# A change to a kernel

A Trainium2 kernel in Tile for eight cores. Each change is traced through the code before it is run; then its result is given, and at the end why.

## The inputs

From the reference program:

~~~python
D_MODEL = 2048
BATCH = 1
SEQ = 256
DEPTH = 2
SB_HEADS = 8
SB_HEAD_DIM = 128
SB_WIDTH = SB_HEADS * SB_HEAD_DIM
SB_BLOCK = 128
RW_HEAD_DIM = 64
RW_WIDTH = D_MODEL - SB_WIDTH
RW_HEADS = RW_WIDTH // RW_HEAD_DIM
RW_DECAY_LORA = 64
RW_AAA_LORA = 64
RW_GATE_LORA = 160
RW_LORA = RW_DECAY_LORA + RW_AAA_LORA + RW_GATE_LORA
RW_SHIFTED = 3 * RW_WIDTH + RW_LORA
EVEN_IN = 3 * SB_WIDTH + RW_SHIFTED
RW_GN_EPS = 64e-5
GLA_HEADS = 4
GLA_KEY = D_MODEL // 2
GLA_VAL = D_MODEL
GLA_DK = GLA_KEY // GLA_HEADS
GLA_DV = GLA_VAL // GLA_HEADS
GLA_GATE_RANK = 16
GLA_TAU = 16.0
GLA_CHUNK = 64
ODD_IN = 2 * GLA_KEY + 2 * GLA_VAL + GLA_GATE_RANK
D_FF = 5632
CONV_W = 3
N_EVEN = (DEPTH + 1) // 2
N_ODD = DEPTH // 2
DN_ALPHA = (2 * DEPTH) ** 0.25
DN_BETA = (8 * DEPTH) ** -0.25
LN_EPS = 1e-5
kernel_name = "hybrid_stickbreak_rwkv7_gla_convffn_deepnorm"
~~~

The reference program's inputs, by name, type and shape, before any split over the cores:

~~~text
x: bfloat16 [1, 256, 2048]
even_w_in: bfloat16 [1, 2048, 6432]
even_shift_mu: bfloat16 [1, 3360]
rw_w0: bfloat16 [1, 1024]
rw_w2: bfloat16 [1, 64, 1024]
rw_a0: bfloat16 [1, 1024]
rw_a2: bfloat16 [1, 64, 1024]
rw_g2: bfloat16 [1, 160, 1024]
rw_k_k: bfloat16 [1, 1024]
rw_k_a: bfloat16 [1, 1024]
rw_r_k: bfloat16 [1, 16, 64]
rw_gn_g: bfloat16 [1, 1024]
rw_gn_b: bfloat16 [1, 1024]
even_w_out: bfloat16 [1, 2048, 2048]
odd_w_in: bfloat16 [1, 2048, 6160]
gla_gate_w2: bfloat16 [1, 16, 1024]
gla_gate_b: bfloat16 [1, 1024]
gla_r_b: bfloat16 [1, 2048]
gla_gn_g: bfloat16 [1, 2048]
gla_gn_b: bfloat16 [1, 2048]
odd_w_out: bfloat16 [1, 2048, 2048]
ln_mix_g: bfloat16 [2, 2048]
ln_mix_b: bfloat16 [2, 2048]
ln_ffn_g: bfloat16 [2, 2048]
ln_ffn_b: bfloat16 [2, 2048]
ffn_w_up: bfloat16 [2, 2048, 11264]
ffn_conv_w: bfloat16 [2, 3, 5632]
ffn_conv_b: bfloat16 [2, 5632]
ffn_w_down: bfloat16 [2, 5632, 2048]
~~~

## The kernel

This version passes the check below. Parts that the changes do not touch are left out, as marked.

~~~python
import math
import ml_dtypes
import numpy as np
import concourse.bass as bass
from concourse import mybir
AF = mybir.ActivationFunctionType
ALU = mybir.AluOpType
BF = mybir.dt.bfloat16
F32 = mybir.dt.float32
T = 128
D = 2048
GROUPS = [list(range(8))]
ALPHA = 4 ** 0.25
LAM = math.exp(-0.5)
LNEXP = "natural_log_exp_and_others"
CORES = ("core_a", "core_b", "hbm")
def input_shard_spec():
    row = (None, CORES)
    return {
        "rw_w0": row, "rw_a0": row, "rw_k_k": row, "rw_k_a": row, "rw_gn_g": row, "rw_gn_b": row,
        "rw_r_k": (None, CORES, None),
        "rw_w2": (None, None, CORES), "rw_a2": (None, None, CORES), "rw_g2": (None, None, CORES),
        "odd_w_out": (None, CORES, None),
        "gla_r_b": row, "gla_gn_g": row, "gla_gn_b": row,
        "ffn_conv_w": (None, None, CORES), "ffn_conv_b": row,
        "ffn_w_down": (None, CORES, None),
    }
def _constants():
    i = np.arange(128)[:, None]
    t = np.arange(128)[None, :]
    ident = (i == t).astype(np.float32)
    strict = (i < t).astype(np.float32)
    incl = (i <= t).astype(np.float32)
    mask4 = np.concatenate([strict, incl, strict, incl], 1)
    levels = []
    for lv in range(1, 8):
        w = 1 << lv
        levels.append(((i // w == t // w) & (i % w < w // 2) & (t % w >= w // 2)).astype(np.float32))
    tri = (i >= t).astype(np.float32)
    ones = np.ones((128, 128), np.float32)
    neg = np.concatenate([np.zeros((128, 128), np.float32), np.where(i < t, 0.0, -1e30)], 1)
    bd = (i // 64 == t // 64).astype(np.float32)
    first = [ident]
    grp = (i // 8 == t // 8) / 2048
    second = [mask4, *levels, tri, ones, neg, bd, bd / 64, ident - bd / 64, grp]
    cat = lambda parts: np.concatenate(parts, 1).astype(ml_dtypes.bfloat16)
    return cat(first), cat(second)
def kernel(tc, ins, outs):
    nc = tc.nc
    V, A, P = nc.vector, nc.scalar, nc.gpsimd
    out = outs[0]
    pid = nc.sync.partition_id()
    head = nc.sync.snap(pid // 2)
    from contextlib import ExitStack
    with ExitStack() as es:
        wp = es.enter_context(tc.sbuf_pool(name="weights", bufs=1))
        sp = es.enter_context(tc.sbuf_pool(name="acts", bufs=1))
        ps = es.enter_context(tc.psum_pool(name="psum", bufs=1))
        def acc():
            return ps.tile([128, 512], F32, name="acc", tag="acc", bufs=4)
        def mx(dt=F32):
            return ps.tile([128, 512 if dt == F32 else 1024], dt, name="mx" if dt == F32 else "mxb", tag="mx", bufs=4)
        def st(shape, dt=F32, name="t", bufs=1, tag=None):
            return sp.tile(shape, dt, name=name, tag=tag or name, bufs=bufs)
        paced = []
        def load(dst, src):
            ins_ = nc.sync.dma_start(out=dst, in_=src)
            if len(paced) >= 3:
                tc.add_manual_dep(ins_.ins, paced[-3].ins.name,
                                  mybir.DependencyInfo(mybir.DependencyClass.Sync, mybir.DependencyReason.DATA),
                                  reason="pace weight loads")
            paced.append(ins_)
            return ins_
        A.preload_act_table_set(LNEXP)
        c1, c2 = _constants()
        c1d, c2d = nc.inline_tensor(c1, name="cst_a"), nc.inline_tensor(c2, name="cst_b")
        selv = np.zeros((8, 8, 128), np.float32)
        for c in range(8):
            for r in range(8):
                selv[c, r, :] = (1.0 / 512) if r // 2 == c // 2 else 0.0
        seld = nc.inline_tensor(selv, name="cst_sel")
        ident = sp.tile([128, 128], BF, name="ident")
        cst = sp.tile([128, c2.shape[1]], BF, name="cst")
        sel = sp.tile([8, 128], F32, name="sel")
        x = ins["x"]
        xtok, xown = [], []
        load(ident[:], c1d[:, :])
        for j in range(2):
            xt = st([128, D], BF, f"big{j}")
            load(xt[:], x[0, j * T:(j + 1) * T, :])
            xtok.append(xt)
        for j in range(2):
            xo = st([128, 256], BF, f"xo{j}")
            nc.sync.dma_start(out=xo[:], in_=x[0, bass.ds(pid * 16 + j * T, 16), :].rearrange("t (g f) -> (t g) f", g=8))
            xown.append(xo)
        mu = ins["even_shift_mu"]
        NR1, NR2 = 16, 64
        rows1 = sp.tile([NR1, 128], BF, name="rows1")
        rows2 = sp.tile([NR2, 128], BF, name="rows2")
# ... lines 100 to 102 left out
        at = [0, 0]
        def rowload(key, n, src, width=128, q=None, late=True):
            tile_ = rows2 if late else rows1
            a0 = at[late]
            (q or (nc.gpsimd if late else nc.scalar)).dma_start(out=tile_[a0:a0 + n, 0:width], in_=src)
            col[key] = (late, a0)
            at[late] += n
        rowload("mu_rkv", 3, mu[0, 0:3072].rearrange("(j n) -> j n", j=3)[:, bass.ds(pid * 128, 128)], q=nc.sync, late=False)
        rowload("mu_l", 2, mu[0, 3072:3328].rearrange("(j n) -> j n", j=2), late=False)
        rowload("mu_l2", 1, mu[0:1, 3328:3360], 32, late=False)
        for key in ("rw_w0", "rw_a0", "rw_k_k", "rw_k_a", "rw_gn_g", "rw_gn_b"):
            rowload(key, 1, ins[key][0:1, :], late=False)
        rowload("rw_r_k", 1, ins["rw_r_k"][0:1].rearrange("o h n -> o (h n)"), late=False)
        rowload("gate_b", 2, ins["gla_gate_b"][0, bass.ds(head * 256, 256)].rearrange("(n p) -> n p", p=128), q=nc.sync)
        for key in ("gla_r_b", "gla_gn_g", "gla_gn_b"):
            rowload(key, 2, ins[key][0].rearrange("(n p) -> n p", p=128))
        for l in range(2):
            for w in range(3):
                rowload(("cw", l, w), 5, ins["ffn_conv_w"][l, w, 0:640].rearrange("(n p) -> n p", p=128))
            rowload(("cb", l), 5, ins["ffn_conv_b"][l, 0:640].rearrange("(n p) -> n p", p=128))
        rowload("cwr", 6, ins["ffn_conv_w"][:, :, 640:704].rearrange("l w p -> (l w) p"), 64)
        rowload("cbr", 2, ins["ffn_conv_b"][:, 640:704], 64)
        lnrows = sp.tile([128, 128], BF, name="lnrows")
        gtok = {}
        for i, key in enumerate(("ln_mix_g", "ln_ffn_g", "ln_mix_b", "ln_ffn_b")):
            nc.gpsimd.dma_start(out=lnrows[i * 32:i * 32 + 32, :], in_=ins[key][:, :].rearrange("l (a p) -> (l a) p", p=128))
            gtok[key] = sp.tile([128, 2, 256], BF, name=f"tok_{key}")
            for t in range(4):
                nc.gpsimd.dma_start(out=gtok[key][8 * t:8 * t + 8], in_=ins[key][:, :].rearrange("l (g f) -> g l f", g=8))
        assert at[0] <= NR1 and at[1] <= NR2, at
        wi = ins["even_w_in"]
        def kload(dst, src):
            src = src.rearrange("(a p) n -> p a n", p=128)
            a = dst.shape[1]
            step = max(1, min(a, 1536 // dst.shape[2]))
            for i in range(0, a, step):
                e = min(a, i + step)
                load(dst[:, i:e], src[:, i:e])
        w_l = wp.tile([128, 16, 288], BF, name="w_l", tag="ga")
        w_g = [wp.tile([128, 2, 16, 128], BF, name=f"w_g{i}", tag=f"g{i}") for i in range(3)]
        w_rkv = [w_g[0][:, 0], w_g[0][:, 1], w_g[1][:, 0]]
        w_qkv = [w_g[1][:, 1], w_g[2][:, 0], w_g[2][:, 1]]
        for hh in range(2):
            kload(w_l[:, hh * 8:hh * 8 + 8], wi[0, hh * 1024:hh * 1024 + 1024, 6144:6432])
        w2p = sp.tile([128, 128], BF, name="w2p")
        a2p = sp.tile([128, 128], BF, name="a2p")
        g2p = sp.tile([128, 2, 128], BF, name="g2p")
        V.memset(w2p[:], 0.0)
        V.memset(a2p[:], 0.0)
        V.memset(g2p[:], 0.0)
        nc.gpsimd.dma_start(out=w2p[0:64, :], in_=ins["rw_w2"][0])
        nc.gpsimd.dma_start(out=a2p[64:128, :], in_=ins["rw_a2"][0])
        nc.gpsimd.dma_start(out=g2p[:, 0, :], in_=ins["rw_g2"][0, 0:128, :])
        nc.gpsimd.dma_start(out=g2p[0:32, 1, :], in_=ins["rw_g2"][0, 128:160, :])
        for i in (1, 0, 2):
            for hh in range(2):
                kload(w_rkv[i][:, hh * 8:hh * 8 + 8], wi[0, hh * 1024:hh * 1024 + 1024, bass.ds(pid * 128 + (3072 + i * 1024), 128)])
            if i == 1:
                load(cst[:], c2d[:, :])
        for i in range(3):
            for hh in range(2):
                kload(w_qkv[i][:, hh * 8:hh * 8 + 8], wi[0, hh * 1024:hh * 1024 + 1024, bass.ds(pid * 128 + i * 1024, 128)])
        w_out = []
        up = []
        mixw = []
        def mix_columns(layer):
            for q in range(4):
                V.tensor_copy(mixw[layer][:, q * 4:q * 4 + 4, :].rearrange("p k (g c) -> p k g c", g=2),
                              up[layer][q][:].rearrange("p k (g c) -> p k g c", g=2)[:, :, :, 640:704])
        down = []
        def load_out(name, layer):
            w = wp.tile([128, 2, D], BF, name=f"w_out{layer}", tag="out")
            for a in range(2):
                src = ins[name][0, a * 128:a * 128 + 128, :] if layer else ins[name][0, bass.ds(pid * 128 + a * 1024, 128), :]
                load(w[:, a, :], src)
            w_out.append(w)
        def load_ffn(layer):
            tiles = []
            for q in range(4):
                u = wp.tile([128, 4, 1408], BF, name=f"up{layer}_{q}", tag=f"up{q}")
                for g in range(2):
                    kload(u[:, :, g * 704:g * 704 + 704],
                          ins["ffn_w_up"][layer, q * 512:q * 512 + 512, bass.ds(pid * 704 + g * 5632, 704)])
                tiles.append(u)
            up.append(tiles)
            mw = wp.tile([128, 16, 128], BF, name=f"mixw{layer}", tag="mixw")
            mixw.append(mw)
            dn = wp.tile([128, 6, D], BF, name=f"down{layer}", tag="down")
            for q in range(5):
                load(dn[:, q, :], ins["ffn_w_down"][layer, q * 128:q * 128 + 128, :])
            P.memset(dn[64:128, 5, :], 0.0)
            load(dn[0:64, 5, :], ins["ffn_w_down"][layer, 640:704, :])
            down.append(dn)
        load_out("even_w_out", 0)
        load_ffn(0)
        wo = ins["odd_w_in"]
        o_dg = wp.tile([128, 16, 16], BF, name="o_dg")
        load(o_dg[:], wo[0, :, 4096:4112].rearrange("(a p) n -> p a n", p=128))
        gw2 = sp.tile([16, 256], BF, name="gw2")
        load(gw2[:], ins["gla_gate_w2"][0, :, bass.ds(head * 256, 256)])
        load(sel[:], seld[bass.ds(pid, 1)].rearrange("a r f -> (a r) f"))
        o_q = wp.tile([128, 16, 256], BF, name="o_q", tag="ga")
        o_k = wp.tile([128, 16, 256], BF, name="o_k", tag="g0")
        o_v = wp.tile([128, 16, 256], BF, name="o_v", tag="g1")
        o_r = wp.tile([128, 16, 256], BF, name="o_r", tag="g2")
        for w, off in ((o_q, head * 256), (o_k, head * 256 + 1024), (o_v, pid * 256 + 2048), (o_r, pid * 256 + 4112)):
            for hh in range(2):
                kload(w[:, hh * 8:hh * 8 + 8], wo[0, hh * 1024:hh * 1024 + 1024, bass.ds(off, 256)])
        load_out("odd_w_out", 1)
        load_ffn(1)
        c = {}
        off = 0
        for key, n in (("mask4", 512), ("lv", 896), ("tri", 128), ("ones", 128), ("neg", 256), ("bd", 128), ("bd64", 128), ("cen", 128), ("grp", 128)):
            c[key] = cst[:, off:off + n]
            off += n
        onef = sp.tile([128, T], F32, name="onef")
        V.memset(onef[:], 1.0)
        reset = sp.tile([128, 256], F32, name="reset")
# ... lines 221 to 223 left out
        eps = sp.tile([128, 3], F32, name="eps")
# ... lines 225 to 229 left out
        def transpose_x(j):
            for half in range(2):
                pt = mx(BF)
                for k in range(8):
                    nc.tensor.transpose(pt[:, k * 128:k * 128 + 128], xtok[j][:, (half * 8 + k) * 128:(half * 8 + k) * 128 + 128], ident[:])
                for e in range(2):
                    dst = xT[j][:, half * 8 + e * 4:half * 8 + e * 4 + 4, :]
                    src = pt[:, e * 512:e * 512 + 512].rearrange("p (k t) -> p k t", k=4)
                    if e == 0:
                        V.tensor_copy(dst, src)
                    else:
                        A.copy(dst, src)
        transpose_x(0)
        prms = [sp.tile([128, n], F32, name=f"prm{n}") for n in (NR1, NR2)]
        prm = prms[0]
        lnp = sp.tile([128, 128], F32, name="lnp")
        def load_params(late):
            n = (NR1, NR2)[late]
            pt = mx(BF)
            nc.tensor.transpose(pt[:, 0:n], (rows1, rows2)[late][:], ident[0:n, 0:n])
            V.tensor_copy(prms[late][:], pt[:, 0:n])
            if late:
                pl = mx(BF)
                nc.tensor.transpose(pl[:, 0:128], lnrows[:], ident[:])
                V.tensor_scalar(lnp[:, 0:64], pl[:, 0:64], math.sqrt(2.0), None, op0=ALU.mult)
                V.tensor_copy(lnp[:, 64:128], pl[:, 64:128])
                for t in gtok.values():
                    P.tensor_copy(t[32:64], t[0:32])
                    P.tensor_copy(t[64:128], t[0:64])
        load_params(0)
        transpose_x(1)
        def pc(key, i=0):
            late, a0 = col[key]
            return prms[late][:, a0 + i:a0 + i + 1]
        identf = sp.tile([128, 128], F32, name="identf")
        V.tensor_copy(identf[:], ident[:])
        grp = sp.tile([128, 128], F32, name="grp")
        V.tensor_copy(grp[:], c["grp"])
        onem = sp.tile([128, 6], F32, name="onem")
        V.tensor_scalar(onem[:], prm[:, 0:6], -1.0, 1.0, op0=ALU.mult, op1=ALU.add)
        onek = sp.tile([128, 1], F32, name="onek")
        V.tensor_scalar(onek[:], pc("rw_k_a"), -1.0, 1.0, op0=ALU.mult, op1=ALU.add)
        spent = [0.0]
        done = set()
        def mm(o, lhsT, rhs, start=True, stop=True):
            spent[0] += math.prod(rhs.shape[1:]) * (0.5e-3 if rhs.dtype == BF else 2e-3)
            nc.tensor.matmul(o, lhsT, rhs, start=start, stop=stop)
        def flip(o, in_):
            spent[0] += 0.066
            nc.tensor.transpose(o, in_, ident[:])
        def proj(o, w, rhs, n=16):
            for k in range(n):
                mm(o, w(k), rhs(k), k == 0, k == n - 1)
        def allgather(j, dst, src, pattern):
            with tc.collective(replica_groups=GROUPS, shared_outs=[dst], sems=1, stream=f"s{j}") as cc:
                (recv,) = cc.sems
                inc = cc.remote_dma_broadcast_einops(dst, src, remote_sem=recv, repeat=pattern)
                cc.wait_inc(recv, inc, acquire=[dst])
        def lnexp(dst, src, scale, bias, pre=1.0):
            A.activation(dst, src, AF.Ln, bias=bias, scale=pre)
            A.activation(dst, dst, AF.Exp, scale=scale)
        ubt = st([128, 6, 2 + 2 * T], BF, "ub", tag="gb")
        ub = [ubt[:, i] for i in range(6)]
        V.memset(ubt[:, :, 0:1], 0.0)
        cin = [st([128, 3, T], F32, f"cin{j}") for j in range(2)]
        for j in range(2):
            P.memset(cin[j][:], 0.0)
        vtp = [st([128, 2, 128], BF, f"vtp{j}") for j in range(2)]
        utp = [st([128, 2, 128], BF, f"utp{j}") for j in range(2)]
        for j in range(2):
            P.memset(vtp[j][:], 0.0)
            P.memset(utp[j][:], 0.0)
        stBD = sp.tile([128, 128], BF, name="stBD")
        P.memset(stBD[:], 0.0)
        sbk = sp.tile([128, 2 * T], BF, name="sbk")
        sbv = sp.tile([128, 2, 128], BF, name="sbv")
        oloc = [st([128, 2, T], BF, f"oloc{j}") for j in range(2)]
        RW = [{} for _ in range(2)]
        def shifted(j, i, ps_ap, dst, npart=128):
            t0 = j * T
            done.add(f"sh{i}{j}")
            A.copy(ub[i][0:npart, 1 + t0:1 + t0 + T], ps_ap)
            um = st([128, T], F32, f"um{j}", bufs=2)
            A.activation(um[0:npart], ps_ap, AF.Identity, scale=onem[0:npart, i:i + 1])
            V.scalar_tensor_tensor(dst, ub[i][0:npart, t0:t0 + T], prm[0:npart, i:i + 1], um[0:npart], op0=ALU.mult, op1=ALU.add)
        def even_rw_in(j):
            R = RW[j]
            xs = lambda k: xT[j][:, k, :]
            lx = st([128, 3, T], F32, f"lx{j}")
            for i, (a, b) in enumerate(((0, 128), (128, 256), (256, 288))):
                p = acc()
                n = b - a
                proj(p[0:n, 0:T], lambda k: w_l[:, k, a:b], xs)
                shifted(j, 3 + i, p[0:n, 0:T], lx[0:n, i, :], n)
                yield 0.0
            ci = cin[j]
            V.tensor_scalar(ci[0:64, 0, :], lx[0:64, 0, :], -2.0, 40.0, op0=ALU.mult, op1=ALU.min)
            V.tensor_scalar(ci[:, 1, :], lx[:, 1, :], -1.0, 40.0, op0=ALU.mult, op1=ALU.min)
            V.tensor_scalar(ci[0:32, 2, :], lx[0:32, 2, :], -1.0, 40.0, op0=ALU.mult, op1=ALU.min)
            th = st([128, T], BF, f"th{j}")
            V.tensor_copy(th[64:128, :], lx[64:128, 0, :])
# ... lines 331 to 336 left out
            for key, i in (("k", 1), ("r", 0), ("v", 2)):
                yield ("at", {"k": 15.8, "r": 20.5, "v": 23.5}[key])
                if j:
                    yield ("wait", f"sh{i}0")
                p = acc()
                proj(p[:, 0:T], lambda k: w_rkv[i][:, k, :], xs)
# ... lines 343 to 366 left out
                EP, EN = R["EP"], R["EN"]
                AR = st([128, 2, T], BF, f"ar{j}")
# ... lines 369 to 373 left out
                PM = st([128, 2, 4, T], BF, f"pm{j}")
# ... lines 375 to 409 left out
        def decay(j, th, sgb):
            R = RW[j]
# ... lines 412 to 424 left out
            S = st([128, 1 + T], F32, f"cs{j}")
# ... lines 426 to 430 left out
            EP = st([128, 1 + T], F32, f"ep{j}")
            A.activation(EP[:], S[:], AF.Exp, scale=-LAM, bias=bias[:, 0:1])
            EN = st([128, T], F32, f"en{j}", tag=f"grs{j}")
# ... lines 434 to 439 left out
        def rw_inverse(j):
            yield ("wait", f"tri{j}")
            R = RW[j]
            LT = R["PM"][:, :, 0, :]
            lv = c["lv"].rearrange("p (l t) -> p l t", l=7)
            ct = lambda l: st([128, 2, T], BF, "ct", bufs=2)
            def level_mask(l):
                C = ct(l)
                V.tensor_tensor(C[:], LT, lv[:, l:l + 1, :].to_broadcast([128, 2, T]), op=ALU.mult)
                return C
            TT = st([128, 2, T], BF, "tt", bufs=3)
# ... lines 451 to 453 left out
            CT = level_mask(1)
# ... lines 455 to 459 left out
            for l in range(1, 7):
# ... lines 461 to 466 left out
                X = st([128, 2, T], BF, "xx", bufs=2)
# ... lines 468 to 483 left out
                TT = TT2
                CT = CTn
            R["TT"] = TT
            done.add(f"inv{j}")
        def rw_out(j):
            yield ("wait", f"rwin{j}")
            R = RW[j]
            PM, AR = R["PM"], R["AR"]
            if j == 1:
                yield ("wait", "out0")
                rw_state()
            yield 0.6
# ... lines 496 to 500 left out
            Z = st([128, 128], BF, f"z{j}")
            V.tensor_copy(Z[:], pz[:, 0:128])
            yield ("wait", f"inv{j}")
            yield 0.55
            pu = mx()
# ... lines 506 to 540 left out
        def rw_state():
            for h in range(2):
                q = slice(64 * h, 64 * h + 64)
                V.tensor_scalar(stBD[q, q], RW[0]["pst"][q, q], RW[1]["em"][q, :], None, op0=ALU.mult)
        def sb_block(j):
# ... lines 546 to 556 left out
            if j == 1:
                yield ("wait", "sbkv0")
            pv = acc()
            proj(pv[:, 0:T], xs, lambda k: w_qkv[2][:, k, :])
            V.tensor_copy(sbv[:, j, :], pv[:, 0:T])
            done.add(f"sbkv{j}")
            W = (j + 1) * T
# ... lines 564 to 578 left out
            if j == 1:
                mm(pf[:, 0:T], c["tri"], s_[:, 0:T], True, False)
                mm(pf[:, 0:T], c["ones"], s_[:, T:2 * T], False, True)
                mm(pf[:, T:2 * T], c["tri"], s_[:, T:2 * T])
            else:
                mm(pf[:, 0:T], c["tri"], s_[:, 0:T])
            V.tensor_tensor(z[:, 0:W], z[:, 0:W], pf[:, 0:W], op=ALU.subtract)
# ... lines 586 to 593 left out
        def scatter_sum(j, src):
            dst = st([128, 256], BF, f"rsd{j}", tag=f"sgb{j}")
            with tc.collective(replica_groups=GROUPS, shared_outs=[dst[:]], shared_ins=[src], sems=1, stream=f"s{j}") as cc:
                (recv,) = cc.sems
                inc = cc.remote_dma_broadcast_einops(dst[:], src, remote_sem=recv, op=ALU.add, sizes=dict(t=16, g=8),
                                                     reduce="R (S t) (g f) -> S (t g) f")
                cc.wait_inc(recv, inc, acquire=[dst[:]], acquire_for_writing=[src])
            return dst
        def token_proj(j, lhs, rhs, n, last_lat=0.0):
            src = st([128, D], BF, f"rsrc{j}", tag=f"xT{j}")
            for h in range(2):
                pair = [acc(), acc()]
                for k in range(n):
                    if k == n - 1 and h == 0:
                        yield last_lat
                    for e in range(2):
                        s = 2 * h + e
                        mm(pair[e][:], lhs(k), rhs(k)[:, s * 512:s * 512 + 512], k == 0, k == n - 1)
                for e in range(2):
                    s = 2 * h + e
                    (A.copy if e else V.tensor_copy)(src[:, s * 512:s * 512 + 512], pair[e][:])
                yield 0.0
            return scatter_sum(j, src[:])
        def stats(j, z, key):
            zb = st([128, 2, 2, T], BF, f"zb{j}")
            V.tensor_copy(zb[:, :, 0, :], z[:])
            A.activation(zb[:, :, 1, :], z[:], AF.Square)
            yield 1.0
            p = mx()
            for n in range(2):
                mm(p[0:1, 0:256], c["ones"][:, 0:1], zb[:, n].rearrange("p a t -> p (a t)"), n == 0, n == 1)
            s1 = st([1, 256], F32, f"s1{j}", tag=f"var{j}")
            V.tensor_copy(s1[:], p[0:1, 0:256])
            s8 = st([8, 256], F32, f"s8{j}")
            allgather(j, s8[:], s1[:], "R p f -> S (R p) f")
            return s8
        I32 = mybir.dt.int32
        def normalize(j, z, s8, weights):
            pm = mx()
            mm(pm[:, 0:1], s8[:, 0:T], weights[:, 0:1])
            mm(pm[:, 1:2], s8[:, T:2 * T], weights[:, 0:1])
            w = st([128, 8], F32, f"nw{j}")
            V.tensor_copy(w[:, 0:2], pm[:, 0:2])
            V.scalar_tensor_tensor(w[:, 2:3], w[:, 0:1], w[:, 0:1], w[:, 1:2], op0=ALU.mult, op1=ALU.subtract)
            V.tensor_scalar(w[:, 2:3], w[:, 2:3], 0.0, -1e-5, op0=ALU.min, op1=ALU.add)
            V.tensor_scalar(w[:, 3:4].bitcast(I32), w[:, 2:3].bitcast(I32), -0.5, float(0x5F3759DF - 0x40000000), op0=ALU.mult, op1=ALU.add)
            V.tensor_scalar(w[:, 4:5], w[:, 2:3], 0.5, None, op0=ALU.mult)
            for _ in range(2):
                V.scalar_tensor_tensor(w[:, 5:6], w[:, 3:4], w[:, 3:4], w[:, 4:5], op0=ALU.mult, op1=ALU.mult)
                V.tensor_scalar(w[:, 3:4], w[:, 5:6], 1.5, w[:, 3:4], op0=ALU.add, op1=ALU.mult)
            yield 2.6
            pb = mx()
            mm(pb[:, 0:T], w[:, 0:1].to_broadcast([128, 128]), identf[:])
            mm(pb[:, T:2 * T], w[:, 3:4].to_broadcast([128, 128]), identf[:])
            zc = st([128, 2, T], F32, f"zc{j}", tag=f"zb{j}")
            V.tensor_tensor(zc[:], z[:], pb[:, 0:T].unsqueeze(1).to_broadcast([128, 2, T]), op=ALU.subtract)
            V.tensor_tensor(zc[:], zc[:], pb[:, T:2 * T].unsqueeze(1).to_broadcast([128, 2, T]), op=ALU.mult)
            return zc
        def layernorm(j, part, which, layer, last=False):
            z = st([128, 256], F32, f"tz{j}", tag=f"lnz{j}")
            sm = st([128, 2], F32, f"tsm{j}")
            V.scalar_tensor_tensor(z[:], hf[j][:], ALPHA, part[:], op0=ALU.mult, op1=ALU.add, accum_out=sm[:, 0:1])
            zq = st([128, 256], F32, f"tq{j}", tag=f"zb{j}")
            A.activation(zq[:], z[:], AF.Square, accum_out=sm[:, 1:2])
            yield 1.1
            pm = mx()
            mm(pm[:, 0:2], grp[:], sm[:])
            mean = pm[:, 0:1]
            w = st([128, 8], F32, f"tw{j}")
            nv, y, t, rs, nm = (w[:, i:i + 1] for i in range(5))
            V.tensor_scalar(nv, mean, mean, pm[:, 1:2], op0=ALU.mult, op1=ALU.subtract)
            V.tensor_scalar(nv, nv, 0.0, -1e-5, op0=ALU.min, op1=ALU.add)
            V.tensor_scalar(y.bitcast(I32), nv.bitcast(I32), -0.5, float(0x5F3759DF - 0x40000000 - 0x400000), op0=ALU.mult, op1=ALU.add)
            for _ in range(2):
                V.scalar_tensor_tensor(t, y, y, nv, op0=ALU.mult, op1=ALU.mult)
                V.tensor_scalar(y, t, 1.5, y, op0=ALU.add, op1=ALU.mult)
            if last:
                zn = st([128, 256], F32, f"tq{j}", tag=f"zb{j}")
                V.tensor_scalar(zn[:], z[:], mean, y, op0=ALU.subtract, op1=ALU.mult)
                V.tensor_tensor(zn[:], zn[:], lastg[0][:], op=ALU.mult)
                ft = st([128, 256], BF, f"ft{j}", tag=f"zn{j}")
                V.tensor_tensor(ft[:], zn[:], gtok[f"ln_{which}_b"][:, layer, :], op=ALU.add)
                return gather(j, ft[:])
            zn = st([128, 256], BF, f"zn{j}")
            V.tensor_scalar(zn[:], z[:], mean, y, op0=ALU.subtract, op1=ALU.mult)
            yield 2.7
            pt = mx(BF)
            for n in range(2):
                flip(pt[:, n * 128:n * 128 + 128], zn[:, n * 128:n * 128 + 128])
            at = (0 if which == "mix" else 32) + layer * 16
            gain, shift = (lnp[:, o:o + 16].unsqueeze(1).to_broadcast([128, 16, 16]) for o in (at, at + 64))
            hg = st([128, 16, 16], F32, f"hg{j}", tag=f"zb{j}")
            V.tensor_tensor(hg[:].rearrange("p t (g n) -> p t g n", n=2), pt[:, 0:256].rearrange("p (n t g) -> p t g n", n=2, g=8),
                            gain.rearrange("p t (g n) -> p t g n", n=2), op=ALU.mult)
            hb = st([128, 16, 16], BF, f"hb{j}")
            V.tensor_tensor(hb[:], hg[:], shift, op=ALU.add)
            g = gather(j, hb[:].rearrange("p t a -> p (t a)"))
            V.tensor_scalar(rs, y, math.sqrt(2.0), None, op0=ALU.mult)
            V.tensor_scalar(nm, mean, rs, -1.0, op0=ALU.mult, op1=ALU.mult)
            h = st([128, 256], F32, f"hf{j}")
            A.activation(h[:], z[:], AF.Identity, scale=rs, bias=nm)
            V.tensor_tensor(h[:], h[:], gtok[f"ln_{which}_g"][:, layer, :], op=ALU.mult)
            V.tensor_tensor(h[:], h[:], gtok[f"ln_{which}_b"][:, layer, :], op=ALU.add)
            hf[j] = h
            return g
        def gather(j, src):
            dst = st([128, 8, 256], BF, f"big{j}", bufs=1)
            allgather(j, dst[:], src, "R p f -> S p R f")
            return dst
        def tokens(g):
            v = g[:].rearrange("p r (t a) -> p a (r t)", a=16)
            return lambda k: v[:, k]
        def out_proj(j, layer):
            return (yield from token_proj(j, lambda a: oloc[j][:, a, :], lambda a: w_out[layer][:, a, :], 2))
        gbs = []
        def ffn(j, layer, g):
            hs = tokens(g)
            if not gbs:
                gbs.append(st([128, 6, 2 + 2 * T], BF, "gb"))
                V.memset(gbs[0][:, :, 0:2], 0.0)
            gb = gbs[0]
            t0 = j * T
            hid = st([128, 6, T], BF, f"hid{j}", tag=f"pm{j}")
            P.memset(hid[64:128, 5, :], 0.0)
            if j == 0:
                mix_columns(layer)
            else:
                yield ("wait", f"conv{layer}0")
            for i in (0, 5, 1, 2, 3, 4):
                yield 0.0
                p = acc()
                m = 128 if i < 5 else 64
                if i < 5:
                    proj(p[:, 0:T], lambda k: up[layer][k // 4][:, k % 4, i * 128:i * 128 + 128], hs)
                    proj(p[:, T:2 * T], lambda k: up[layer][k // 4][:, k % 4, 704 + i * 128:704 + i * 128 + 128], hs)
                    cw = [pc(("cw", layer, w), i) for w in range(3)]
                    cb = pc(("cb", layer), i)
                else:
                    proj(p[:, 0:T], lambda k: mixw[layer][:, k, :], hs)
                    cw = [pc("cwr", layer * 3 + w) for w in range(3)]
                    cb = pc("cbr", layer)
                q = slice(0, m)
                u = p[q, T:2 * T]
                if i == 5:
                    ux = st([64, T], F32, f"ux{j}", bufs=2, tag=f"um{j}")
                    A.copy(ux[:], p[64:128, 0:T])
                    u = ux[:]
                A.copy(gb[q, i, 2 + t0:2 + t0 + T], p[q, 0:T])
                ct = st([128, T], F32, f"cv{j}", bufs=2, tag=f"um{j}")
                A.activation(ct[q], p[q, 0:T], AF.Identity, scale=cw[2][q], bias=cb[q])
                V.scalar_tensor_tensor(ct[q], gb[q, i, 1 + t0:1 + t0 + T], cw[1][q], ct[q], op0=ALU.mult, op1=ALU.add)
                V.scalar_tensor_tensor(ct[q], gb[q, i, t0:t0 + T], cw[0][q], ct[q], op0=ALU.mult, op1=ALU.add)
                A.activation(ct[q], ct[q], AF.Gelu)
                V.tensor_tensor(hid[q, i, :], ct[q], u, op=ALU.mult)
            done.add(f"conv{layer}{j}")
            order = (5, 0, 1, 2, 3, 4)
            return (yield from token_proj(j, lambda k: hid[:, order[k], :], lambda k: down[layer][:, order[k], :], 6, 0.3))
        attT = [st([128, T], BF, f"attT{j}") for j in range(2)]
        for j in range(2):
            P.memset(attT[j][:], 0.0)
        gst = sp.tile([128, 2, 256], BF, name="gst")
        def gla(j, g):
            hs = tokens(g)
            pd = acc()
            proj(pd[0:16, 0:T], lambda k: o_dg[:, k, :], hs)
            dg = st([16, T], BF, f"dg{j}")
            V.tensor_copy(dg[:], pd[0:16, 0:T])
# ... lines 761 to 765 left out
            for n in range(2):
                V.tensor_scalar(la[:, n, :], pg[:, n * T:n * T + T], pc("gate_b", n), None, op0=ALU.add)
            lt = st([128, 2, T], F32, f"lt{j}", tag=f"cin{j}")
            A.preload_act_table_set(LNEXP)
            A.activation(lt[:], la[:], AF.Abs)
            A.activation(lt[:], lt[:], AF.Exp, scale=-1.0)
            A.activation(lt[:], lt[:], AF.Ln, bias=1.0)
            V.scalar_tensor_tensor(la[:], la[:], 0.0, lt[:], op0=ALU.min, op1=ALU.subtract)
            b = st([128, 2, T], F32, f"gb_{j}", tag=f"sw{j}")
            V.tensor_tensor_scan(b[:].rearrange("p n t -> p (n t)"), reset[:], la[:].rearrange("p n t -> p (n t)"), 0.0, op0=ALU.mult, op1=ALU.add)
            ep = st([128, 2, T], F32, f"gep{j}", tag=f"pm{j}")
            en = st([128, 2, T], F32, f"gen{j}", tag=f"zb{j}")
            A.activation(ep[:], b[:], AF.Exp, scale=1.0 / 16)
            A.activation(en[:], b[:], AF.Exp, scale=-1.0 / 16)
            yield 0.0
            pq = acc()
            for n in range(2):
                proj(pq[:, n * T:n * T + T], lambda k: o_q[:, k, n * 128:n * 128 + 128], hs)
            pk = acc()
            for n in range(2):
                proj(pk[:, n * T:n * T + T], lambda k: o_k[:, k, n * 128:n * 128 + 128], hs)
            qd = st([128, 2, T], BF, f"qd{j}", tag=f"rw_k{j}")
            ki = st([128, 2, T], BF, f"ki{j}", tag=f"rw_r{j}")
            kx = st([128, 2, T], BF, f"gkx{j}", tag=f"nkk{j}")
            v3 = lambda p: p[:, 0:256].rearrange("p (n t) -> p n t", n=2)
            V.scalar_tensor_tensor(qd[:], v3(pq), 256 ** -0.5, ep[:], op0=ALU.mult, op1=ALU.mult)
            V.tensor_tensor(ki[:], v3(pk), en[:], op=ALU.mult)
            for n in range(2):
                V.tensor_scalar(kx[:, n, 0:64], ki[:, n, 0:64], ep[:, n, 63:64], None, op0=ALU.mult)
            V.tensor_copy(kx[:, :, 64:128], ki[:, :, 64:128])
            yield 0.0
            pv = acc()
            proj(pv[:, 0:256], hs, lambda k: o_v[:, k, :])
            vt = st([128, 256], BF, f"gvt{j}", tag=f"rwb{j}")
            A.copy(vt[:], pv[:, 0:256])
            yield 0.4
            pa = mx()
            for n in range(2):
                mm(pa[0:64, 0:64], ki[:, n, 0:64], qd[:, n, 0:64], n == 0, n == 1)
            pa2 = mx()
            for n in range(2):
                mm(pa2[:, 0:64], kx[:, n, :], qd[:, n, 64:128], n == 0, n == 1)
            incl = c["mask4"][:, 128:256]
            V.tensor_tensor(attT[j][0:64, 0:64], pa[0:64, 0:64], incl[0:64, 0:64], op=ALU.mult)
            V.tensor_tensor(attT[j][:, 64:128], pa2[:, 0:64], incl[:, 64:128], op=ALU.mult)
            if j == 0:
                pt = mx(BF)
# ... lines 813 to 815 left out
                A.copy(kxt[:], pt[:, 0:256])
            else:
                qs = st([128, 2, T], BF, "qs", tag="rw_g1")
                V.tensor_copy(qs[:, :, 0:64], qd[:, :, 0:64])
                for n in range(2):
                    V.tensor_scalar(qs[:, n, 64:128], qd[:, n, 64:128], ep[:, n, 63:64], None, op0=ALU.mult)
            if j == 1:
                yield ("wait", "gst")
            yield 0.6
            po = mx()
            for n in range(2):
                mm(po[:, n * T:n * T + T], vt[:, n * 128:n * 128 + 128], attT[j][:], True, j == 0)
                if j == 1:
                    for m in range(2):
# ... lines 830 to 832 left out
            if j == 0:
                pS = mx()
                for n in range(2):
                    mm(pS[:, n * 256:n * 256 + 256], kxt[:, n * 128:n * 128 + 128], vt[:])
                for n in range(2):
                    V.tensor_scalar(gst[:, n, :], pS[:, n * 256:n * 256 + 256], ep[:, n, 127:128], None, op0=ALU.mult)
                done.add("gst")
            s8 = yield from stats(j, o, "gla")
            yield 0.0
            pr = acc()
            for n in range(2):
                proj(pr[:, n * T:n * T + T], lambda k: o_r[:, k, n * 128:n * 128 + 128], hs)
            rb = st([128, 2, T], F32, f"rb{j}", tag=f"cin{j}")
            sg = st([128, 2, T], F32, f"sg{j}", tag=f"lx{j}")
            for n in range(2):
                V.tensor_scalar(rb[:, n, :], pr[:, n * T:n * T + T], pc("gla_r_b", n), None, op0=ALU.add)
            V.tensor_scalar(sg[:], rb[:], -1.0, 40.0, op0=ALU.mult, op1=ALU.min)
            A.preload_act_table_set(LNEXP)
            A.activation(sg[:], sg[:], AF.Exp)
            A.activation(sg[:], sg[:], AF.Ln, bias=1.0)
            A.activation(sg[:], sg[:], AF.Exp, scale=-1.0)
            V.tensor_tensor(rb[:], rb[:], sg[:], op=ALU.mult)
            yield 1.6
            zc = yield from normalize(j, o, s8, sel[:])
            for n in range(2):
                V.tensor_scalar(zc[:, n, :], zc[:, n, :], pc("gla_gn_g", n), pc("gla_gn_b", n), op0=ALU.mult, op1=ALU.add)
            V.tensor_tensor(oloc[j][:], zc[:], rb[:], op=ALU.mult)
            done.add(f"gla{j}")
        def final(j, g):
            nc.sync.dma_start(out=out[0, j * T:(j + 1) * T, :].rearrange("(r t) (g f) -> (t g) r f", t=16, g=8), in_=g[:])
        lastg = [None]
        def main(j):
            yield ("at", 9.5 if j == 0 else 12.0)
            yield from even_rw_in(j)
            yield from rw_out(j)
            if j == 0:
                load_params(1)
            yield ("wait", f"sb{j}")
            yield 1.8
            z = yield from out_proj(j, 0)
            yield 6.0
            g = yield from layernorm(j, z, "mix", 0)
            yield 3.8
            yield "fill"
            z = yield from ffn(j, 0, g)
            yield "chain"
            yield 6.0
            g = yield from layernorm(j, z, "ffn", 0)
            yield 3.8
            yield from gla(j, g)
            yield 1.5
            z = yield from out_proj(j, 1)
            yield 6.0
            g = yield from layernorm(j, z, "mix", 1)
            yield 3.8
            yield "fill"
            if j == 0:
                yield ("wait", "gla1")
                lastg[0] = st([128, 256], F32, "lastg", tag="reset")
                V.tensor_scalar(lastg[0][:], gtok["ln_ffn_g"][:, 1, :], math.sqrt(2.0), None, op0=ALU.mult)
            z = yield from ffn(j, 1, g)
            yield "chain"
            yield 6.0
            g = yield from layernorm(j, z, "ffn", 1, True)
            final(j, g)
        def run(streams):
            clock = 0.0
            live = [dict(gen=g, rank=r, fill=0, ready=0.0, wait=None, i=i) for i, (r, g) in enumerate(streams)]
            while live:
                free = [q for q in live if q["wait"] is None or q["wait"] in done]
                now = [q for q in free if q["ready"] <= clock]
                pick = min(now, key=lambda q: q["rank"] + q["fill"]) if now else min(free, key=lambda q: q["ready"])
                clock = max(clock, pick["ready"])
                pick["wait"] = None
                spent[0] = 0.0
                try:
                    what = next(pick["gen"])
                except StopIteration:
                    live.remove(pick)
                    clock += spent[0]
                    continue
                clock += spent[0]
                pick["ready"] = clock
                if isinstance(what, float):
                    pick["ready"] = clock + what
                elif isinstance(what, str):
                    pick["fill"] = 10 if what == "fill" else 0
                elif what[0] == "at":
                    pick["ready"] = max(clock, what[1])
                else:
                    pick["wait"] = what[1]
        ET = mybir.EngineType
        with tc.manual_schedule(engines={ET.PE, ET.DVE, ET.Activation}):
            run([(0, main(0)), (0.5, rw_inverse(0)), (1, sb_block(0)), (2, main(1)), (2.5, rw_inverse(1)), (3, sb_block(1))])
~~~

## The check

Each version is built for the chip and then run in the instruction-level simulator with its race detector on. The run must end, and the outputs must be finite and agree with the reference within bounds. A version can fail by a data race, a semaphore race, a deadlock, NaN or inf, wrong values, a read of memory that it has not written, or a refusal by the build. The simulator fills memory that was never written with NaN and refuses most reads of bytes that still belong to an earlier tile. Tile gives a tile its slot at its first write; tiles of one tag take their slots in the order in which the code first writes them, while other ready work may be reordered; a deadlock over slots is found when the kernel is built.

## Change 1, to the kernel above

~~~diff
--- before.py
+++ after.py
@@ -47,7 +47,18 @@
     return cat(first), cat(second)
 def kernel(tc, ins, outs):
     nc = tc.nc
-    V, A, P = nc.vector, nc.scalar, nc.gpsimd
+    busy = {"pe": 0.0, "dve": 0.0, "act": 0.0}
+    class Counted:
+        def __init__(self, engine, key, fixed, each):
+            self.engine, self.key, self.fixed, self.each = engine, key, fixed, each
+        def __getattr__(self, name):
+            call = getattr(self.engine, name)
+            def counted(*args, **kw):
+                if args and hasattr(args[0], "shape"):
+                    busy[self.key] += self.fixed + self.each * math.prod(args[0].shape[1:])
+                return call(*args, **kw)
+            return counted
+    V, A, P = Counted(nc.vector, "dve", 0.08, 1.04e-3), Counted(nc.scalar, "act", 0.1, 0.85e-3), nc.gpsimd
     out = outs[0]
     pid = nc.sync.partition_id()
     head = nc.sync.snap(pid // 2)
@@ -129,6 +140,9 @@
             gtok[key] = sp.tile([128, 2, 256], BF, name=f"tok_{key}")
             for t in range(4):
                 nc.gpsimd.dma_start(out=gtok[key][8 * t:8 * t + 8], in_=ins[key][:, :].rearrange("l (g f) -> g l f", g=8))
+        for t in gtok.values():
+            P.tensor_copy(t[32:64], t[0:32])
+            P.tensor_copy(t[64:128], t[0:64])
         assert at[0] <= NR1 and at[1] <= NR2, at
         wi = ins["even_w_in"]
         def kload(dst, src):
@@ -142,18 +156,18 @@
         w_g = [wp.tile([128, 2, 16, 128], BF, name=f"w_g{i}", tag=f"g{i}") for i in range(3)]
         w_rkv = [w_g[0][:, 0], w_g[0][:, 1], w_g[1][:, 0]]
         w_qkv = [w_g[1][:, 1], w_g[2][:, 0], w_g[2][:, 1]]
-        for hh in range(2):
-            kload(w_l[:, hh * 8:hh * 8 + 8], wi[0, hh * 1024:hh * 1024 + 1024, 6144:6432])
         w2p = sp.tile([128, 128], BF, name="w2p")
         a2p = sp.tile([128, 128], BF, name="a2p")
         g2p = sp.tile([128, 2, 128], BF, name="g2p")
         V.memset(w2p[:], 0.0)
         V.memset(a2p[:], 0.0)
         V.memset(g2p[:], 0.0)
-        nc.gpsimd.dma_start(out=w2p[0:64, :], in_=ins["rw_w2"][0])
-        nc.gpsimd.dma_start(out=a2p[64:128, :], in_=ins["rw_a2"][0])
-        nc.gpsimd.dma_start(out=g2p[:, 0, :], in_=ins["rw_g2"][0, 0:128, :])
-        nc.gpsimd.dma_start(out=g2p[0:32, 1, :], in_=ins["rw_g2"][0, 128:160, :])
+        nc.scalar.dma_start(out=w2p[0:64, :], in_=ins["rw_w2"][0])
+        nc.scalar.dma_start(out=a2p[64:128, :], in_=ins["rw_a2"][0])
+        nc.scalar.dma_start(out=g2p[:, 0, :], in_=ins["rw_g2"][0, 0:128, :])
+        nc.scalar.dma_start(out=g2p[0:32, 1, :], in_=ins["rw_g2"][0, 128:160, :])
+        for hh in range(2):
+            kload(w_l[:, hh * 8:hh * 8 + 8], wi[0, hh * 1024:hh * 1024 + 1024, 6144:6432])
         for i in (1, 0, 2):
             for hh in range(2):
                 kload(w_rkv[i][:, hh * 8:hh * 8 + 8], wi[0, hh * 1024:hh * 1024 + 1024, bass.ds(pid * 128 + (3072 + i * 1024), 128)])
@@ -187,10 +201,11 @@
             up.append(tiles)
             mw = wp.tile([128, 16, 128], BF, name=f"mixw{layer}", tag="mixw")
             mixw.append(mw)
-            dn = wp.tile([128, 6, D], BF, name=f"down{layer}", tag="down")
+            dn = down[0] if layer else wp.tile([128, 6, D], BF, name="down")
             for q in range(5):
                 load(dn[:, q, :], ins["ffn_w_down"][layer, q * 128:q * 128 + 128, :])
-            P.memset(dn[64:128, 5, :], 0.0)
+            if layer == 0:
+                P.memset(dn[64:128, 5, :], 0.0)
             load(dn[0:64, 5, :], ins["ffn_w_down"][layer, 640:704, :])
             down.append(dn)
         load_out("even_w_out", 0)
@@ -253,9 +268,6 @@
                 nc.tensor.transpose(pl[:, 0:128], lnrows[:], ident[:])
                 V.tensor_scalar(lnp[:, 0:64], pl[:, 0:64], math.sqrt(2.0), None, op0=ALU.mult)
                 V.tensor_copy(lnp[:, 64:128], pl[:, 64:128])
-                for t in gtok.values():
-                    P.tensor_copy(t[32:64], t[0:32])
-                    P.tensor_copy(t[64:128], t[0:64])
         load_params(0)
         transpose_x(1)
         def pc(key, i=0):
@@ -269,13 +281,12 @@
         V.tensor_scalar(onem[:], prm[:, 0:6], -1.0, 1.0, op0=ALU.mult, op1=ALU.add)
         onek = sp.tile([128, 1], F32, name="onek")
         V.tensor_scalar(onek[:], pc("rw_k_a"), -1.0, 1.0, op0=ALU.mult, op1=ALU.add)
-        spent = [0.0]
         done = set()
         def mm(o, lhsT, rhs, start=True, stop=True):
-            spent[0] += math.prod(rhs.shape[1:]) * (0.5e-3 if rhs.dtype == BF else 2e-3)
+            busy["pe"] += math.prod(rhs.shape[1:]) * (0.5e-3 if rhs.dtype == BF else 2e-3)
             nc.tensor.matmul(o, lhsT, rhs, start=start, stop=stop)
         def flip(o, in_):
-            spent[0] += 0.066
+            busy["pe"] += 0.066
             nc.tensor.transpose(o, in_, ident[:])
         def proj(o, w, rhs, n=16):
             for k in range(n):
@@ -293,14 +304,14 @@
         V.memset(ubt[:, :, 0:1], 0.0)
         cin = [st([128, 3, T], F32, f"cin{j}") for j in range(2)]
         for j in range(2):
-            P.memset(cin[j][:], 0.0)
+            V.memset(cin[j][:], 0.0)
         vtp = [st([128, 2, 128], BF, f"vtp{j}") for j in range(2)]
         utp = [st([128, 2, 128], BF, f"utp{j}") for j in range(2)]
         for j in range(2):
-            P.memset(vtp[j][:], 0.0)
-            P.memset(utp[j][:], 0.0)
+            V.memset(vtp[j][:], 0.0)
+            V.memset(utp[j][:], 0.0)
         stBD = sp.tile([128, 128], BF, name="stBD")
-        P.memset(stBD[:], 0.0)
+        V.memset(stBD[:], 0.0)
         sbk = sp.tile([128, 2 * T], BF, name="sbk")
         sbv = sp.tile([128, 2, 128], BF, name="sbv")
         oloc = [st([128, 2, T], BF, f"oloc{j}") for j in range(2)]
@@ -606,6 +617,8 @@
                 for k in range(n):
                     if k == n - 1 and h == 0:
                         yield last_lat
+                    elif k and n > 2:
+                        yield 0.0
                     for e in range(2):
                         s = 2 * h + e
                         mm(pair[e][:], lhs(k), rhs(k)[:, s * 512:s * 512 + 512], k == 0, k == n - 1)
@@ -725,6 +738,7 @@
                 m = 128 if i < 5 else 64
                 if i < 5:
                     proj(p[:, 0:T], lambda k: up[layer][k // 4][:, k % 4, i * 128:i * 128 + 128], hs)
+                    yield 0.0
                     proj(p[:, T:2 * T], lambda k: up[layer][k // 4][:, k % 4, 704 + i * 128:704 + i * 128 + 128], hs)
                     cw = [pc(("cw", layer, w), i) for w in range(3)]
                     cb = pc(("cb", layer), i)
@@ -750,7 +764,7 @@
             return (yield from token_proj(j, lambda k: hid[:, order[k], :], lambda k: down[layer][:, order[k], :], 6, 0.3))
         attT = [st([128, T], BF, f"attT{j}") for j in range(2)]
         for j in range(2):
-            P.memset(attT[j][:], 0.0)
+            V.memset(attT[j][:], 0.0)
         gst = sp.tile([128, 2, 256], BF, name="gst")
         def gla(j, g):
             hs = tokens(g)
@@ -777,13 +791,15 @@
             en = st([128, 2, T], F32, f"gen{j}", tag=f"zb{j}")
             A.activation(ep[:], b[:], AF.Exp, scale=1.0 / 16)
             A.activation(en[:], b[:], AF.Exp, scale=-1.0 / 16)
-            yield 0.0
+            yield "fill"
             pq = acc()
             for n in range(2):
                 proj(pq[:, n * T:n * T + T], lambda k: o_q[:, k, n * 128:n * 128 + 128], hs)
+                yield 0.0
             pk = acc()
             for n in range(2):
                 proj(pk[:, n * T:n * T + T], lambda k: o_k[:, k, n * 128:n * 128 + 128], hs)
+                yield 0.0
             qd = st([128, 2, T], BF, f"qd{j}", tag=f"rw_k{j}")
             ki = st([128, 2, T], BF, f"ki{j}", tag=f"rw_r{j}")
             kx = st([128, 2, T], BF, f"gkx{j}", tag=f"nkk{j}")
@@ -798,6 +814,7 @@
             proj(pv[:, 0:256], hs, lambda k: o_v[:, k, :])
             vt = st([128, 256], BF, f"gvt{j}", tag=f"rwb{j}")
             A.copy(vt[:], pv[:, 0:256])
+            yield "chain"
             yield 0.4
             pa = mx()
             for n in range(2):
@@ -838,10 +855,11 @@
                     V.tensor_scalar(gst[:, n, :], pS[:, n * 256:n * 256 + 256], ep[:, n, 127:128], None, op0=ALU.mult)
                 done.add("gst")
             s8 = yield from stats(j, o, "gla")
-            yield 0.0
+            yield "fill"
             pr = acc()
             for n in range(2):
                 proj(pr[:, n * T:n * T + T], lambda k: o_r[:, k, n * 128:n * 128 + 128], hs)
+                yield 0.0
             rb = st([128, 2, T], F32, f"rb{j}", tag=f"cin{j}")
             sg = st([128, 2, T], F32, f"sg{j}", tag=f"lx{j}")
             for n in range(2):
@@ -852,7 +870,8 @@
             A.activation(sg[:], sg[:], AF.Ln, bias=1.0)
             A.activation(sg[:], sg[:], AF.Exp, scale=-1.0)
             V.tensor_tensor(rb[:], rb[:], sg[:], op=ALU.mult)
-            yield 1.6
+            yield "chain"
+            yield 0.8
             zc = yield from normalize(j, o, s8, sel[:])
             for n in range(2):
                 V.tensor_scalar(zc[:, n, :], zc[:, n, :], pc("gla_gn_g", n), pc("gla_gn_b", n), op0=ALU.mult, op1=ALU.add)
@@ -870,21 +889,21 @@
             yield ("wait", f"sb{j}")
             yield 1.8
             z = yield from out_proj(j, 0)
-            yield 6.0
+            yield 5.0
             g = yield from layernorm(j, z, "mix", 0)
-            yield 3.8
+            yield 3.4
             yield "fill"
             z = yield from ffn(j, 0, g)
             yield "chain"
-            yield 6.0
+            yield 5.0
             g = yield from layernorm(j, z, "ffn", 0)
-            yield 3.8
+            yield 3.4
             yield from gla(j, g)
             yield 1.5
             z = yield from out_proj(j, 1)
-            yield 6.0
+            yield 5.0
             g = yield from layernorm(j, z, "mix", 1)
-            yield 3.8
+            yield 3.4
             yield "fill"
             if j == 0:
                 yield ("wait", "gla1")
@@ -892,33 +911,35 @@
                 V.tensor_scalar(lastg[0][:], gtok["ln_ffn_g"][:, 1, :], math.sqrt(2.0), None, op0=ALU.mult)
             z = yield from ffn(j, 1, g)
             yield "chain"
-            yield 6.0
+            yield 5.0
             g = yield from layernorm(j, z, "ffn", 1, True)
             final(j, g)
         def run(streams):
-            clock = 0.0
-            live = [dict(gen=g, rank=r, fill=0, ready=0.0, wait=None, i=i) for i, (r, g) in enumerate(streams)]
+            clock = dict.fromkeys(busy, 0.0)
+            live = [dict(gen=g, rank=r, fill=0, ready=0.0, wait=None) for r, g in streams]
             while live:
+                now = max(clock["pe"], clock["dve"] - 1.0, clock["act"] - 1.0)
                 free = [q for q in live if q["wait"] is None or q["wait"] in done]
-                now = [q for q in free if q["ready"] <= clock]
-                pick = min(now, key=lambda q: q["rank"] + q["fill"]) if now else min(free, key=lambda q: q["ready"])
-                clock = max(clock, pick["ready"])
+                able = [q for q in free if q["ready"] <= now]
+                pick = min(able, key=lambda q: q["rank"] + q["fill"]) if able else min(free, key=lambda q: q["ready"])
+                start = max(now, pick["ready"])
                 pick["wait"] = None
-                spent[0] = 0.0
-                try:
-                    what = next(pick["gen"])
-                except StopIteration:
+                busy.update(pe=0.0, dve=0.0, act=0.0)
+                what = next(pick["gen"], "end")
+                used = [e for e in busy if busy[e]]
+                for e in used:
+                    clock[e] = max(clock[e], start) + busy[e]
+                clock["pe"] = max(clock["pe"], start)
+                over = max([clock[e] for e in used], default=start)
+                pick["ready"] = max(over, start)
+                if isinstance(what, float):
+                    pick["ready"] = max(over, start + busy["pe"] + what)
+                elif what == "end":
                     live.remove(pick)
-                    clock += spent[0]
-                    continue
-                clock += spent[0]
-                pick["ready"] = clock
-                if isinstance(what, float):
-                    pick["ready"] = clock + what
                 elif isinstance(what, str):
                     pick["fill"] = 10 if what == "fill" else 0
                 elif what[0] == "at":
-                    pick["ready"] = max(clock, what[1])
+                    pick["ready"] = max(start, what[1])
                 else:
                     pick["wait"] = what[1]
         ET = mybir.EngineType
~~~

### Trace

1. The hunks, in order.
 - `Counted` wraps V and A and adds to `busy`; no memory is touched.
 - The `gtok` doubling copies move from `load_params(1)` to just after their DMAs.
 - `w2p`, `a2p`, `g2p` loads go from the Pool queue to the ACT queue, ahead of the `w_l` loads.
 - `dn` becomes `down[0] if layer else wp.tile(...)`: one tile for both layers, and the row 64:128 memset runs once.
 - `spent` becomes `busy["pe"]`.
 - Pool memsets of `cin`, `vtp`, `utp`, `stBD`, `attT` become V memsets.
 - New yields stand in `token_proj`, `ffn`, `gla`; `acc` banks are then held across them.
 - Delays change, and `run` is rewritten with three clocks.

2. `Counted`. `__getattr__` is reached only for names not set in `__init__`, so `engine`, `key`, `fixed`, `each` resolve normally. `A.preload_act_table_set(LNEXP)` passes a string, which has no `shape`, so only the call is forwarded. `(A.copy if e else V.tensor_copy)(src[...], ...)` receives a wrapped callable. Operands pass through unchanged.

3. `gtok`. Who writes `t[0:32]` before the copy? The four DMAs `gtok[key][8 * t:8 * t + 8]` cover partitions 0 to 31, and the copies follow them in the code. `t[64:128]` reads `t[0:64]`, whose upper half is written by the preceding copy on other Q7 cores. The Trainium skill says consecutive Pool instructions need a semaphore there; Tile tracks this overlap as a RAW and emits the wait. All later readers of `gtok` come after it in the code. Ordered.

4. `w2p` and its neighbours. `V.memset(w2p[:], 0.0)` precedes `nc.scalar.dma_start(out=w2p[0:64, :], ...)`, a tracked WAW. An ACT-issued plain DMA is allowed, and it keeps the same source and destination shapes. The memsets wait on nothing from ACT.

5. The V memsets are BF16 or F32 into SBUF, legal on the Vector engine, and each stands before the tile's printed readers. `stBD` is written by `rw_state` later. Nothing is left unwritten.

6. `run`. `next(pick["gen"], "end")` returns the default at exhaustion; `elif what == "end"` stands before the `str` branch, so the stream is removed. Tuples reach the `"at"` or wait branch. For a step using no engine, `used` is empty and `default=start` applies. The scheduler terminates if each wait name is added to `done`, and those names are unchanged in the printed lines.

7. `acc` with 4 slots. In the late phase only `main(0)` and `main(1)` are live. `token_proj` holds a `pair` of 2 across the new yields, `gla` holds `pq` and `pk`, `ffn` holds one `p`. Is a fifth live tile possible between two streams? Each holds at most 2, so 4 at most. The pair's copies are issued in the step that finishes its last matmul, before any further `acc()` of that stream. The four slots suffice for the two.

8. `down`. When are the layer-1 loads written, relative to the layer-0 reads? `load_ffn(0)` and `load_ffn(1)` are both called in the prologue, long before `run(streams)`. Before the change, `down1` was a separate tile of tag `down`, so its loads waited for the release of `down0`, after all its readers. Now both calls write one tile: layer 0 writes `dn[:, q, :]` and `dn[0:64, 5, :]`, then layer 1 writes the same bytes, and only then come the reads `down[layer][:, order[k], :]`. `down[0]` and `down[1]` are the same object. Dependencies follow program order, so the layer-0 matmuls are RAW on the layer-1 loads. At least, layer 0 would multiply by layer-1 weights.

9. Can those reads run at all? The layer-1 load chain must be followed. Each load has a Sync dependency on `paced[-3]`. For `up1_3`, `kload` on a [128, 4, 704] slice has step min(4, 1536 // 704) = 2, so 2 loads per `g`, 4 in all: U1 to U4. Then D0 to D4 and D5 (`dn[0:64, 5, :]`), positions 5 to 10. D5 (10) waits on D2 (7), which waits on U4 (4). So D5 cannot start until U4 has completed.

10. U4 writes `up1_3`, tag `up3` with `bufs=1`. Its slot comes free only when `up0_3` is released, which depends on all its readers: `mix_columns(0)` and the layer-0 projections of `ffn(0, 0, g)` and of `ffn(1, 0, g)` (`up[layer][k // 4]` for k = 12 to 15).

11. Where do the stream-1 projections stand on TensorE against the first stream-0 down matmul? TensorE is in `manual_schedule`, so its order is the code's order. Stream 1 executes `yield ("wait", f"conv{layer}0")` before its loop. Stream 0 runs `done.add("conv00")` and, without a yield, enters `token_proj`: `yield` conditions at k = 0 are false (`k == n - 1` is false with n = 6, `elif k` is false), so it emits `mm(pair[e][:], lhs(0), rhs(0)...)` with `order[0] = 5` in the same `next`. So the matmul reading `down[0][:, 5, :]` precedes every stream-1 layer-0 projection on TensorE, whatever the clocks say.

12. The cycle: that matmul waits for D5; D5 waits for D2, then U4; U4 waits for the release of `up0_3`; the release waits for stream 1's layer-0 projections; these stand behind that matmul on TensorE. Is there an escape by reordering loads? The pacing edges fix D5 after U4, and the slot edge fixes U4 after the release. No printed line breaks the loop.

13. Remaining places. The new yields in `gla` only interleave matmuls in different banks; parts of `gla`, `even_rw_in`, `decay`, `rw_inverse`, `rw_out` and `sb_block` are left out and are not used in the finding. The `down` space is unchanged: one [128, 6, 2048] tile as before.

14. Weighing. Two consequences of the shared `dn` were found: wrong layer-0 weights (step 8) and the closed wait cycle (steps 9 to 12). The cycle is met first, since the layer-0 down product never executes, and it holds on every schedule. As it runs through a slot, the build is expected to report a deadlock.

Verdict before the run: it deadlocks (chance of passing: 3 in 100).

### Result

The version deadlocked.

~~~text
concourse.bass_interp.DeadlockException: Deadlock detected!
Tile up1_0_270 (needed by I-271, InstDMACopy from kernel.py::78) is waiting for a slot of tag 'up0' of pool 'weights' (bufs=1); all of that tag's slots are held by up0_0_213.
If the tiles on a line above must be live at the same time, raise bufs= for their tag or give some of them another tag.
Core 0, ins I-272, InstDMACopy from kernel.py::78 deadlocked waiting for instruction I-271, InstDMACopy from kernel.py::78 to start in instruction I-272
Core 0, ins I-273, InstDMACopy from kernel.py::78 deadlocked waiting for instruction I-272, InstDMACopy from kernel.py::78 to start in instruction I-273
Core 0, ins I-278, InstDMACopy from kernel.py::78 deadlocked waiting for instruction I-277, InstDMACopy from kernels/tile_own_8c2b48c6
~~~

## Trying a fix

Steps 8 to 12 found it. The message shows its slot edge at the first quarter: up1_0_270, needed by I-271, waits for tag 'up0', held by up0_0_213; I-272 waits for I-271. The cut end hides the rest. Each layer needs its own down tile, with its own zeroed rows.

~~~diff
--- before.py
+++ after.py
@@ -202,9 +202,8 @@
             mw = wp.tile([128, 16, 128], BF, name=f"mixw{layer}", tag="mixw")
             mixw.append(mw)
-            dn = down[0] if layer else wp.tile([128, 6, D], BF, name="down")
+            dn = wp.tile([128, 6, D], BF, name=f"down{layer}", tag="down")
             for q in range(5):
                 load(dn[:, q, :], ins["ffn_w_down"][layer, q * 128:q * 128 + 128, :])
-            if layer == 0:
-                P.memset(dn[64:128, 5, :], 0.0)
+            P.memset(dn[64:128, 5, :], 0.0)
             load(dn[0:64, 5, :], ins["ffn_w_down"][layer, 640:704, :])
             down.append(dn)
~~~

Layer-0 products then depend only on layer-0 loads, and `down1` takes the slot after both streams' layer-0 reads; the wait for "gla1" puts these before `ffn(0, 1, g)`. The restored memset covers rows 64 to 128, which the matmul reads. Space is unchanged. The main risk is a second fault hidden so far: the new `run` order could need a fifth `acc` bank, or use a shared tag too early beside a stream whose lines are left out. Chance of passing: 82 in 100.

The patched version passed the check.

The run confirms that a `down` tile per layer opens the cycle, and no fifth `acc` bank or early shared tag stopped it; the patched version was not run on a chip. The patch cures the fault. It gives up the shared tile and the single memset: layer 1's `down` loads and memset wait again for the last reader of `down0`. The two edits were not tested apart.

## Why change 1 failed

The rule is Tile's dependency tracking: a read of a tile waits for every earlier write to that same tile, in code order, of the bytes that it reads. Both `load_ffn` calls stand before `run(streams)`, so one shared tile puts the layer-1 loads in front of the layer-0 product. Before the change, the second tile of tag `down` protected these lines: its writes waited for the readers of `down0`, and no layer-0 read waited for them. The message shows the slot end of the cycle; the matmul end follows from the code.

On a chip. The build stops while the instructions are being ordered, so no program exists and nothing reaches a chip.

The trace in hindsight. Steps 9 to 12 decided it and hold: the pacing chain 10, 7, 4, the one slot per `up` tag, and the down matmul issued ahead of stream 1's projections. Step 10 follows `up1_3` with tag `up3`; the message prints the first of the four tiles, which has the same kind of readers and closes the same cycle. Step 8's second fault, layer-1 weights in the layer-0 product, was never reached; the patched version has a tile per layer and so does not have it. Step 7 takes only two streams as live, a guess since `sb_block` is partly left out; the patched version keeps those yields and passes.

To carry over. When two weight generations that were separate tiles of one tag become one tile, and the second load stands in the code before a read meant for the first generation, that read gets the second generation's data and waits for its load: follow that load's pacing and slot waits and see whether they lead back to the reader.
